# A change to a kernel

A Trainium2 kernel in Tile. Each change is traced through the code before it is run; then its result is given, and at the end why.

## The inputs

From the reference program:

~~~python
D_MODEL = 1024
BATCH = 1
SEQ = 512
DEPTH = 1
CHUNK = 64
Q_BLOCK = 128
GLA_HEADS = 4
GLA_DK = 64
GLA_DV = 128
GLA_LOWRANK = 16
GLA_TAU = 16.0
FOX_HEADS = 8
FOX_HD = 64
D_FF = 2816
CONV_W = 3
EPS = 1e-6
GLA_WIDTH = GLA_HEADS * GLA_DV
FOX_WIDTH = FOX_HEADS * FOX_HD
IN_SPLITS = (GLA_HEADS * GLA_DK, GLA_HEADS * GLA_DK, GLA_WIDTH, GLA_WIDTH, GLA_LOWRANK,
             FOX_WIDTH, FOX_WIDTH, FOX_WIDTH, FOX_HEADS, D_MODEL, D_MODEL)
IN_COLS = sum(IN_SPLITS)
IN_OFFSETS = tuple(int(v) for v in np.cumsum(IN_SPLITS)[:-1])
kernel_name = 'hybrid_gla_fox_convffn_block'
_drawn_inputs = setup_inputs
def setup_inputs(seed: int = 0) -> dict:
    key = jax.random.key(seed)
    ks = jax.random.split(key, 20)
    L = DEPTH
    nrm = jax.random.normal
    return {
        'x': nrm(ks[0], (BATCH, SEQ, D_MODEL), jnp.float32),
        'norm_mix_g': 1.0 + 0.02 * nrm(ks[1], (L, D_MODEL), jnp.float32),
        'w_in': nrm(ks[2], (L, D_MODEL, IN_COLS), jnp.float32) * D_MODEL ** -0.5,
        'gla_alpha_w2': nrm(ks[3], (L, GLA_LOWRANK, GLA_HEADS * GLA_DK), jnp.float32) * GLA_LOWRANK ** -0.5,
        'gla_alpha_b': 0.1 * nrm(ks[4], (L, GLA_HEADS * GLA_DK), jnp.float32),
        'gla_out_norm_g': 1.0 + 0.02 * nrm(ks[5], (L, GLA_WIDTH), jnp.float32),
        'fox_forget_b': 3.0 + nrm(ks[6], (L, FOX_HEADS), jnp.float32),
        'fox_q_norm_g': 1.0 + 0.02 * nrm(ks[7], (L, FOX_HD), jnp.float32),
        'fox_k_norm_g': 1.0 + 0.02 * nrm(ks[8], (L, FOX_HD), jnp.float32),
        'gate_b': 0.1 * nrm(ks[9], (L, 2, D_MODEL), jnp.float32),
        'w_gla_branch': nrm(ks[10], (L, GLA_WIDTH, D_MODEL), jnp.float32) * GLA_WIDTH ** -0.5,
        'w_fox_branch': nrm(ks[11], (L, FOX_WIDTH, D_MODEL), jnp.float32) * FOX_WIDTH ** -0.5,
        'w_out': nrm(ks[12], (L, D_MODEL, D_MODEL), jnp.float32) * D_MODEL ** -0.5,
        'norm_ffn_g': 1.0 + 0.02 * nrm(ks[13], (L, D_MODEL), jnp.float32),
        'w_up': nrm(ks[14], (L, D_MODEL, 2 * D_FF), jnp.float32) * D_MODEL ** -0.5,
        'conv_w': nrm(ks[15], (L, CONV_W, D_FF), jnp.float32) * CONV_W ** -0.5,
        'conv_b': 0.02 * nrm(ks[16], (L, D_FF), jnp.float32),
        'w_down': nrm(ks[17], (L, D_FF, D_MODEL), jnp.float32) * D_FF ** -0.5,
        'norm_final_g': 1.0 + 0.02 * nrm(ks[18], (D_MODEL,), jnp.float32),
    }
def setup_inputs(seed=0):
    import zlib
    import numpy as np
    out = dict(_drawn_inputs(seed))
    spreads = {}
    factors = {'norm_mix_g': 3.38,
     'gla_alpha_b': 3.805,
     'gla_out_norm_g': 8.0,
     'fox_q_norm_g': 8.0,
     'fox_k_norm_g': 8.0,
     'gate_b': 3.737,
     'norm_ffn_g': 11.284,
     'conv_b': 16.702,
     'norm_final_g': 8.444}
    for name, (base, spread) in spreads.items():
        noise = np.random.default_rng([zlib.crc32(name.encode()), seed]).standard_normal(out[name].shape)
        drawn = base * np.exp(spread * noise) if base else spread * noise
        out[name] = __import__('jax').numpy.asarray(drawn.astype(out[name].dtype))
    for name, factor in factors.items():
        out[name] = (out[name] * factor).astype(out[name].dtype)
    return out
~~~

## The kernel

This version passes the check below. Parts that the changes do not touch are left out, as marked.

~~~python
from contextlib import ExitStack
import concourse.bass as bass
import concourse.tile as tile
from concourse import mybir
from concourse._compat import with_exitstack
from concourse.masks import make_identity
F32 = mybir.dt.float32
F32R = mybir.dt.float32r
BF16 = mybir.dt.bfloat16
I32 = mybir.dt.int32
AF = mybir.ActivationFunctionType
ALU = mybir.AluOpType
AX = mybir.AxisListType
PSUM = bass.MemoryType.PSUM
P = 128
T = 512
NT = T // P
D = 1024
KD = D // P
DFF = 2816
NF = DFF // P
CH = 64
NC = T // CH
GH, GDK, GDV, GLR = 4, 64, 128, 16
FH, FD = 8, 64
EPS = 1e-6
TAU = 16.0
C_MIX, C_FFN, C_AB, C_OG, C_GB, C_CW, C_CB, C_FB, C_QG, C_KG = 0, 8, 16, 18, 22, 38, 104, 126, 127, 128
NPP = 129
H = T // 2
KB = NF // 2
NPB = (KB + 1) // 2
NTAIL = 5
NSPARE = 4
# ... lines 35 to 52 stand in the diff
NRAW = 2
NW = 3
NCL = 2
NSS = (NF - NCL) // 2
WIDE = range(1, NSS - 1)
PRELOADED = 2
# ... lines 59 to 75 stand in the diff
def hybrid_kernel(ctx: ExitStack, tc, xT, xt, wp, wu, wd, wf, wn, pp, aw2, fing, out):
    nc = tc.nc
    mm = nc.tensor.matmul
    cpool = ctx.enter_context(tc.tile_pool(name="cpool", bufs=1))
    wpool = ctx.enter_context(tc.tile_pool(name="wpool", bufs=1))
    banks_of = {}
    es_ps = []
    def psum(keep=0, **tags):
        while len(es_ps) > keep:
            es_ps.pop().close()
        for tag, bufs in tags.items():
            es_ps.append(ExitStack())
            banks_of[tag] = es_ps[-1].enter_context(
                tc.tile_pool(name="ps_" + tag, bufs=bufs, space=PSUM, reuse_waits="tile")
# ... lines 90 to 92 left out
    def pmm():
        return bank("mm")
# ... lines 95 to 100 left out
    dpool = ctx.enter_context(tc.tile_pool(name="dpool", bufs=1, space=bass.MemoryType.DRAM))
    wsum = [dpool.tile([P, KB * 512], F32, name=f"wsum{i}") for i in range(4)]
    b11, b12, b21, b22 = (wd[i] for i in range(4))
    down_blocks = [b11, wsum[0], wsum[1], b21, wsum[2], b22, wsum[3]]
    copies_at, adds_at = {}, {}
    def parts_at(at, found, todo):
        parts = [(i, b, slice(j * 1024, min((j + 1) * 1024, KB * 512))) for i, b in todo for j in range(NPB)]
# ... lines 108 to 128 stand in the diff
        nonlocal rotation
# ... lines 130 to 139 stand in the diff
                fresh(o11[HELD.index(c)])
    for p in OUT[1:]:
        for r in range(2):
            new, before, place = {
                2: (o21, None, "raw"), 3: (o22, None, "rawz"), 7: (o12, 3, None), 5: (o12, None, "zr"),
                6: (o22, 5, None), 4: (o21, 6, None),
            }[p]
            at_out[p, r] = len(recipes)
            recipes.append((new[r], at_out[before, r] if before else None, 1024, place))
    recipes += [(w, None, 1024, "raw" if i > 1 else "rawz") for i, w in enumerate(wps[n_out + 8 :])]
    steps = sorted((7 * g + at, g, p) for g in range(NSS) for p, at in SLOT.items())
    steps = [(g, p) for _, g, p in steps]
    NPLAIN = len(recipes)
    at_step = {}
    def place_of(g, b):
        return f"raw{2 * (g % 2) + (b + g // 2) % 2}"
    last_places = ["raw", place_of(NSS, 0), place_of(NSS, 1), "raw", place_of(NSS + 1, 0), place_of(NSS + 1, 1)]
    last_pieces = []
    for b in down_blocks:
        for i in range(NPB):
            m = min(1024, KB * 512 - i * 1024)
            last_pieces.append((b[:, i * 1024 : i * 1024 + m], None, m, last_places[len(last_pieces) % 6]))
    NP = len(recipes) + len(steps) + len(last_pieces)
    at_last = []
    for g, p in steps:
        u11, u12, u21, u22 = (wu[i][:, g * 1024 : (g + 1) * 1024] for i in range(4))
        new, before, place = {
            1: (u11, None, "raw"), 2: (u21, None, "raw"), 3: (u22, None, place_of(g, 1)), 7: (u12, 3, None),
            5: (u12, None, place_of(g, 0)), 6: (u22, 5, None), 4: (u21, 6, None),
        }[p]
        at_step[g, p] = len(recipes)
        recipes.append((new, at_step[g, before] if before else None, 1024, place))
        if g == NSS - 1 and p in EARLY:
            at_last.append(len(recipes))
            recipes.append(last_pieces[len(at_last) - 1])
    for r in last_pieces[len(at_last) :]:
        at_last.append(len(recipes))
        recipes.append(r)
    then = {}
# ... lines 179 to 192 stand in the diff
        if g + 1 < NSS:
            if g > 0:
                behind(at_step[g, 2], "sum", at_step[g + 1, 5], at_step[g + 1, 1])
            behind(at_step[g, 1], "load", at_step[g + 1, 1])
            behind(at_step[g, 2], "load", at_step[g + 1, 2])
        if g + 2 < NSS:
            behind(at_step[g, 7], "load", at_step[g + 2, 5])
            behind(at_step[g, 4], "load", at_step[g + 2, 3])
    behind(NPLAIN - 2, "load", at_step[0, 1])
    behind(NPLAIN - 1, "load", at_step[0, 2])
# ... lines 203 to 208 stand in the diff
    def load_raw(n):
        new, _, m, place = recipes[n]
        if n < KD:
            raws[n] = slabs[n]
        elif place in raw_pools:
            raws[n] = raw_pools[place].tile([P, 1024], F32, tag=place, name=place, bufs=NRAW)
        else:
            raws[n] = rawx_pool[0].tile([P, 1024], F32, tag=place, name="rawx")
        for c in (slice(0, WF // 2), slice(WF // 2, WF)) if n == 0 else (slice(0, m),):
            last_load[:] = [nc.sync.dma_start(raws[n][:, c], new[:, c])]
    def load_ahead(n):
        for i in range(n, min(NPLAIN, n + 2 * NRAW)):
            if i not in raws and recipes[i][1] is None:
                load_raw(i)
    def split_next():
# ... lines 224 to 226 left out
        raw, m = raws[n], recipes[n][2]
        if n in spare:
            hi, lo = spare[n]()
        else:
            hi = wpool.tile([P, 1024], F32R, tag="wh", name="wh", bufs=NW)
            lo = wpool.tile([P, 1024], F32R, tag="wl", name="wl", bufs=NW)
        if n < KD:
            if n > 0:
                copied[:] = [nc.scalar.copy(out=hi[:, :WF], in_=raw)]
                copied.append(nc.vector.tensor_sub(out=lo[:, :WF], in0=raw, in1=hi[:, :WF].bitcast(F32)))
# ... lines 237 to 267 left out
    def piece(ahead=NW):
        n = taken[0]
        taken[0] += 1
        split_to(n + ahead + sum(i in spare for i in range(n, n + ahead)))
        return splits[n]
    def mm3(ps, ah, al, bh, bl, start, stop, **k):
        mm(ps, lhsT=ah, rhs=bh, start=start, stop=False, **k)
        mm(ps, lhsT=ah, rhs=bl, start=False, stop=False, **k)
        mm(ps, lhsT=al, rhs=bh, start=False, stop=stop, **k)
    def feature_tile(ps, w, xh, xl, w0=0, nk=KD, m=P):
        wh, wl = w
# ... lines 279 to 281 left out
    def token_group(xh, xl, done, n_pieces=4, per=2, n_ax=0):
        banks = []
        last = n_pieces * per - 1
        for i in range(n_pieces):
            wh, wl = piece()
            for tt in range(NT):
                if i == 0:
                    banks.append(pax() if tt < n_ax else pmm())
                t = slice(tt * P, (tt + 1) * P)
                for j in range(per):
                    k = i * per + j
                    c = slice(j * 512, (j + 1) * 512)
                    mm3(banks[tt], xh[k][:, t], xl[k][:, t], wh[:, c], wl[:, c], k == 0, k == last)
                if k == last:
                    done(tt, banks[tt])
                yield
# ... lines 298 to 307 left out
        for _ in range(3):
# ... lines 309 to 312 left out
    for _ in range(NWARM):
# ... lines 314 to 317 left out
    ident = cpool.tile([P, P], F32, name="ident")
# ... lines 319 to 324 left out
    def col(c, rows=P):
        return ppt[:rows, c : c + 1]
# ... lines 327 to 337 left out
    rt = cpool.tile([P, NT], F32, name="rt")
    rb = cpool.tile([P, T], F32, name="rb")
    cpool.tile([P, 80], F32, name="padc")
    def rms_of_sum(s, dst_t, dst_b, pool, tag, between=lambda: None):
        ps = pax()
        for tt in range(NT):
# ... lines 344 to 348 left out
        ps = pax()
        for tt in range(NT):
# ... lines 351 to 354 left out
        nc.scalar.copy(out=dst_b, in_=ps)
        return last
    work = []
    def fill(n=1 << 30):
        while n > 0 and work:
            try:
                next(work[0])
                n -= 1
            except StopIteration:
                work.pop(0)
# ... lines 365 to 368 left out
    xh, xl = (
# ... lines 370 to 373 left out
    zpool = es_z.enter_context(tc.tile_pool(name="zpool", bufs=1, side="right"))
    ogr = [zpool.tile([P, T], F32, tag="og", name=f"ogr{h}", bufs=GH) for h in range(GH)]
    zpool.tile([P, 120], F32, name="padz")
    raw_pools["rawz"] = es_z.enter_context(tc.tile_pool(name="rawz", bufs=1, side="right"))
    es_q = ExitStack()
    qpool = es_q.enter_context(tc.tile_pool(name="qpool", bufs=1))
    qf = qpool.tile([P, NT, 512], F32, name="qf")
    kf = qpool.tile([P, NT, 512], F32, name="kf")
    vf = qpool.tile([P, NT, 512], F32, name="vf")
# ... lines 383 to 387 left out
    gpool = raw_pools["rawp"] = es_g.enter_context(tc.tile_pool(name="gpool", bufs=1))
# ... lines 389 to 398 left out
    def first_product(k, i):
        wh, wl = splits[k]
# ... lines 401 to 426 left out
    for k in range(KD):
# ... lines 428 to 441 left out
        else:
            sq = gpool.tile([P, T], F32, tag="sq", name="sq", bufs=2)
# ... lines 444 to 465 left out
    aw2s = gpool.tile([88, 2 * P], F32R, name="aw2s")
    nc.gpsimd.memset(aw2s.bitcast(F32), 0.0)
    nc.scalar.copy(out=aw2s[0:24], in_=aw2t)
    nc.scalar.copy(out=aw2s[64:88], in_=aw2t)
    nc.vector.tensor_sub(out=aw2s[32:56], in0=aw2t, in1=aw2s[0:24].bitcast(F32))
    gls = gpool.tile([88, T], F32R, name="gls")
    ready = nc.gpsimd.tensor_copy(out=tick, in_=xl[KD - 1][:, 0:1].bitcast(F32))
    with tc.issue_after(ready.ins):
        nc.gpsimd.memset(gls.bitcast(F32), 0.0)
    gqs = cpool.tile([P, 1], F32, name="gqs")
    with tc.issue_after(low.ins):
# ... lines 477 to 483 stand in the diff
    work += [token_group(xh, xl, put_v, n_ax=2)]
    rms_of_sum(ssum, rt, rb, cpool, "r1", between=lambda: last_first(range(4)))
    nc.vector.tensor_mul(out=fg, in0=fg, in1=rb[:24])
    nc.scalar.copy(out=gls[0:24], in_=fg)
    nc.scalar.copy(out=gls[32:56], in_=fg)
    nc.vector.tensor_sub(out=gls[64:88], in0=fg, in1=gls[0:24].bitcast(F32))
    kg = gpool.tile([P, 2, T], F32, tag="kg", name="kg")
    qg = gpool.tile([P, 2, T], F32, tag="qg", name="qg")
    for ps, dst in zip(first, (kg[:, 0, :], kg[:, 1, :], qg[:, 0, :], qg[:, 1, :])):
        nc.vector.tensor_mul(out=dst, in0=ps, in1=rb)
    fill(4)
    tz = gpool.tile([P, 2, T], F32, tag="tz", name="tz")
    mz = gpool.tile([P, 2, T], F32, tag="mz", name="mz")
    ft8, fm8 = (gpool.tile([P, T], F32, tag=tag, name=tag) for tag in ("ft", "fm"))
    ft, fm = ft8[:FH], fm8[:FH]
    for j in range(2):
        pz = pax()
        mm(pz, lhsT=aw2s[:, j * P : (j + 1) * P], rhs=gls, start=True, stop=True)
        nc.scalar.activation(out=tz[:, j, :], in_=pz, func=AF.Abs, bias=col(C_AB + j))
        nc.vector.tensor_scalar(
            out=mz[:, j, :], in0=pz, scalar1=col(C_AB + j), scalar2=0.0, op0=ALU.add, op1=ALU.min
        )
    nc.scalar.activation(out=ft, in_=fg[:FH], func=AF.Abs, bias=col(C_FB, FH))
    nc.vector.tensor_scalar(out=fm, in0=fg[:FH], scalar1=col(C_FB, FH), scalar2=0.0, op0=ALU.add, op1=ALU.min)
    nc.scalar.activation(out=tz, in_=tz, func=AF.Exp, scale=-1.0)
    nc.scalar.activation(out=ft, in_=ft, func=AF.Exp, scale=-1.0)
# ... lines 510 to 534 left out
    nc.vector.tensor_sub(out=mzc, in0=bzc[:, :, CH - 1 : CH].broadcast_to([P, 2 * NC, CH]), in1=bzc)
    nc.scalar.activation(out=e1, in_=bz, func=AF.Exp, scale=1.0 / TAU)
    nc.scalar.activation(out=e2, in_=bz, func=AF.Exp, scale=-1.0 / TAU)
    nc.scalar.activation(out=dec.unsqueeze(2), in_=bzc[:, :, CH - 1 : CH], func=AF.Exp, scale=1.0 / TAU)
    e3 = mz
    nc.scalar.activation(out=e3, in_=mz, func=AF.Exp, scale=1.0 / TAU)
    fill()
# ... lines 542 to 545 left out
    nc.vector.scalar_tensor_tensor(out=e1, in0=qg, scalar=GDK ** -0.5, in1=e1, op0=ALU.mult, op1=ALU.mult)
    qe = e1
    nrt = gpool.tile([P, NT], F32, name="nrt")
    nc.vector.tensor_scalar_mul(out=nrt, in0=rt, scalar1=-1.0)
    def squares(dst, ssq, tt):
        sq = gpool.tile([P, 512], F32, tag="fsq", name="fsq", bufs=1)
        nc.scalar.activation(out=sq, in_=dst[:, tt, :], func=AF.Square)
        nc.vector.tensor_reduce(
            out=ssq[:, tt, :], in_=sq.rearrange("p (h d) -> p h d", d=FD), axis=AX.X, op=ALU.add
        )
    def qk_norm(dst, ssq, tts):
        n = len(tts) * FH
        rq = gpool.tile([P, NT * FH], F32, tag="rq", name="rq", bufs=2)[:, :n]
        rsqrt_mean(rq, ssq[:, tts[0] : tts[-1] + 1].rearrange("p a b -> p (a b)"), n, 1.0 / FD, gpool, f"rq{n}")
        for i, tt in enumerate(tts):
            d3 = dst[:, tt, :].rearrange("p (h d) -> p h d", d=FD)
# ... lines 562 to 574 stand in the diff
    h11, h12, h21, h22 = (xin[j][:, :, i * H : (i + 1) * H] for i in range(2) for j in range(2))
    sources = {5: h22, 7: h21, 6: h11, 3: h12}
    pair_ops = {}
    def pair_sums(u, after):
        with tc.issue_after(after.ins):
# ... lines 580 to 582 left out
            else:
                for out, a, b in ((h11, h22, h11), (h12, h12, h11)):
                    nc.vector.scalar_tensor_tensor(
                        out=out, in0=a, scalar=-1.0, in1=b, op0=ALU.mult, op1=ALU.subtract
                    )
    lows_left = []
    def pair_split(p, after, tag, tag_low=None):
        hi = gpool.tile([P, K2, H], F32R, tag=tag, name="h" + tag)
        if tag_low is not None:
            lo = gpool.tile([P, K2, H], F32R, tag=tag_low, name="l" + tag_low)
        else:
            if not lows_left:
                lows = gpool.tile([P, K2, T], F32R, tag="x2", name="lx2")
                lows_left.extend(lows[:, :, i * H : (i + 1) * H] for i in range(2))
            lo = lows_left.pop()
        nc.scalar.copy(out=hi, in_=sources[p])
        with tc.issue_after(after.ins):
            nc.vector.tensor_sub(out=lo, in0=sources[p], in1=hi.bitcast(F32))
        pair_ops[p] = (hi, lo)
    def pair_operand(p, k, t):
        if p in pair_ops:
            return (a[:, k, t] for a in pair_ops[p])
# ... lines 605 to 612 stand in the diff
            new = p in (5, 1, 6)
            wh, wl = piece()
            for t2 in range(2):
                if r == 0 and new:
                    banks.setdefault(name, []).append(pmm())
                ps = banks[name][t2]
                t = slice(t2 * P, (t2 + 1) * P)
                for j in range(2):
                    c = slice(j * 512, (j + 1) * 512)
                    ah, al = pair_operand(p, 2 * r + j, t)
                    mm3(
                        ps, ah, al, wh[:, c], wl[:, c], new and r == j == 0, r == j == 1,
# ... lines 625 to 662 stand in the diff
        pt = pax()
# ... lines 664 to 670 stand in the diff
    for i in range(4):
        tag = ("ft", "fm", "sc2", "sc3")[i]
        sc = gpool.tile([P, 4, P], F32, tag=tag, name=tag)
        with tc.issue_after(ready.ins):
# ... lines 675 to 681 stand in the diff
            t = slice(tt * P, (tt + 1) * P)
            c = slice((2 * (tt % 2) + j) * P, (2 * (tt % 2) + j + 1) * P)
# ... lines 684 to 690 stand in the diff
        pair_sums(u, last_dve)
    pair_split(5, last_dve, "tz", "mz")
    pkv = [pax() for _ in range(NT)]
    def chunk_kv(c, j):
        i = 2 * (c // 2 % 2) + j
        return pkv[c // 4 * 2 + c % 2][:, i * GDV : (i + 1) * GDV]
    for tt in range(NT):
        for j in range(2):
            for par in range(2):
                for c in range(2 * tt, min(2 * tt + 2, NC - 1)):
                    r = slice(c % 2 * CH, (c % 2 + 1) * CH)
                    mm(
                        chunk_kv(c, j)[par * CH : (par + 1) * CH],
                        lhsT=kdt[r, tt, j, par * CH : (par + 1) * CH],
                        rhs=vg[r, tt, (2 * j + par) * GDV : (2 * j + par + 1) * GDV],
# ... lines 706 to 712 stand in the diff
                    last_dve = nc.vector.tensor_copy(out=prev[:, j, 1, :], in_=chunk_kv(c, j))
                else:
                    last_dve = nc.vector.scalar_tensor_tensor(
                        out=prev[:, j, c + 1, :], in0=prev[:, j, c, :], scalar=dec[:, j * NC + c : j * NC + c + 1],
                        in1=chunk_kv(c, j), op0=ALU.mult, op1=ALU.add,
# ... lines 718 to 738 stand in the diff
    quarters = [(t2, j, slice((2 * t2 + j) * GDV, (2 * t2 + j + 1) * GDV)) for t2 in range(2) for j in range(2)]
    for u in range(2):
        for par in range(2):
            for t2, j, c in quarters:
                h = 2 * j + par
                mm(
                    obs[u][par][:, c], lhsT=scs[2 * u + par][:, 2 * t2 + j, :],
                    rhs=vg[:, 2 * u + t2, h * GDV : (h + 1) * GDV],
                    start=(t2 == j == 0), stop=False, skip_group_check=True,
                )
    for u in range(2):
        for t2, j, c in quarters:
            for par in range(2):
                r = slice(par * CH, (par + 1) * CH)
                for cp in range(2):
                    ck = 2 * (2 * u + t2) + cp
                    mm(
                        obs[u][par][cp * CH : (cp + 1) * CH, c], lhsT=qe[r, j, ck * CH : (ck + 1) * CH],
                        rhs=prev[r, j, ck, :], start=False, stop=True, skip_group_check=True,
                    )
    for u in range(2):
        for par in range(2):
            for t2, j, c in quarters:
                junk = gpool.tile([P, GDV], F32, tag="gjunk", name="gjunk", bufs=2)
                nc.scalar.activation(
                    out=junk, in_=obs[u][par][:, c], func=AF.Square, accum_out=gssq[:, u, par, t2, j : j + 1]
                )
# ... lines 766 to 774 stand in the diff
    oth, otl = ([opool.tile([P, T], F32R, tag="ot", name=f"ot{c}{i}", bufs=2 * GH) for i in range(GH)] for c in "hl")
# ... lines 776 to 793 stand in the diff
        pk = bank("lg")
        for tt in range(NT):
            nc.tensor.transpose(pk[:, tt * P : (tt + 1) * P], kf[:, tt, pair * P : (pair + 1) * P], ident)
        kh, kl = (fpool.tile([P, T], F32R, tag=tag, name=tag, bufs=2) for tag in ("kh", "kl"))
        nc.scalar.copy(out=kh, in_=pk)
        nc.vector.tensor_sub(out=kl, in0=pk, in1=kh.bitcast(F32))
        qk[pair] = [kh, kl]
    def prepare_q(pair):
        pq = bank("lg")
        for tt in range(NT):
            nc.tensor.transpose(pq[:, tt * P : (tt + 1) * P], qf[:, tt, pair * P : (pair + 1) * P], ident)
        qh, ql = (fpool.tile([P, T], F32R, tag=tag, name=tag, bufs=2) for tag in ("qh", "ql"))
        nc.scalar.activation(out=qh, in_=pq, func=AF.Copy, scale=gqs)
        nc.vector.scalar_tensor_tensor(
            out=ql, in0=pq, scalar=gqs, in1=qh.bitcast(F32), op0=ALU.mult, op1=ALU.subtract
        )
        qk[pair] += [qh, ql]
    def prepare_v(h):
        hd = slice(h * FD, (h + 1) * FD)
        v2 = vs[h] = fpool.tile([P, NT, 2, FD], F32R, tag="v2", name="v2", bufs=2)
        nc.scalar.copy(out=v2[:, :, 0, :], in_=vf[:, :, hd])
        nc.vector.tensor_sub(out=v2[:, :, 1, :], in0=vf[:, :, hd], in1=v2[:, :, 0, :].bitcast(F32))
    last_copy = []
    probs, pts = {}, {}
    def logits(pair, qbs):
        kh, kl, qh, ql = qk[pair]
# ... lines 820 to 848 left out
    def transposed(h, qbs):
        pr = probs.pop((h, qbs))
        pt = bank("pt")
# ... lines 852 to 864 left out
    def values(h):
        v2 = vs[h]
# ... lines 867 to 885 left out
        nc.scalar.copy(out=ol, in_=po[other])
# ... lines 887 to 891 left out
        nc.scalar.copy(out=oth[pair], in_=o)
# ... lines 893 to 920 left out
    fill()
# ... lines 922 to 924 left out
    x2pool = ctx.enter_context(tc.tile_pool(name="x2pool", bufs=1, reuse_waits="tile"))
    held_place = x2pool.tile([P, 2 * KB * H], F32R, tag="act2", name="held")
    for r in range(2):
        spare[at_out[1, r]] = lambda r=r: tuple(
            held_place[:, (2 * r + i) * 1024 : (2 * r + i + 1) * 1024] for i in range(2)
        )
    x2d = dpool.tile([P, NT, D], F32, name="x2d")
    es_b = ExitStack()
    bpool = es_b.enter_context(tc.tile_pool(name="bpool", bufs=1, reuse_waits="tile"))
    ogh = [bpool.tile([P, T], F32R, name=f"ogh{i}") for i in range(GH)]
    ogl = []
    def operand(n, m=H, halves="hl"):
        ts = [bpool.tile([P, KD // 2, m], F32R, name=f"o{c}{n}") for c in halves]
        return [[t[:, k] for k in range(KD // 2)] for t in ts]
    o1, o7, o3, o65, o24 = operand(1), operand(7), operand(3), operand(65, T), operand(24, T, "h")
    o24.append([])
    oops = {1: (o1, 0), 7: (o7, 0), 3: (o3, 0), 6: (o65, 0), 5: (o65, H), 2: (o24, 0), 4: (o24, H)}
    def halve(o, k, src):
        nc.scalar.copy(out=o[0][k], in_=src)
        nc.vector.tensor_sub(out=o[1][k], in0=src, in1=o[0][k].bitcast(F32))
    def minus_sum(out, a, b):
        nc.vector.scalar_tensor_tensor(out=out, in0=a, scalar=-1.0, in1=b, op0=ALU.mult, op1=ALU.subtract)
# ... lines 947 to 971 stand in the diff
        pf = pmm()
        feature_tile(pf, w, oth, otl, w0=GH, nk=GH)
        z = zf[c]
        sigmoid(zg[c], zg[c], bias=col(C_GB + c))
        last_sigmoid = sigmoid(z, z, bias=col(C_GB + KD + c))
        nc.vector.tensor_mul(out=zg[c], in0=pg, in1=zg[c])
        nc.vector.tensor_mul(out=z, in0=pf, in1=z)
        if c < KD // 2:
            y = zg[c]
            nc.gpsimd.tensor_add(out=y, in0=z, in1=y)
            halve(o1, c, y[:, :H])
            s = bpool.tile([P, T], F32, tag="sg", name="s", bufs=2)[:, :H]
            nc.vector.tensor_sub(out=s, in0=y[:, :H], in1=y[:, H:])
            halve(o7, c, s)
        else:
            k = c - KD // 2
            nc.gpsimd.tensor_add(out=z, in0=z, in1=zg[c])
            y = zg[k]
# ... lines 990 to 992 left out
            s = bpool.tile([P, T], F32, tag="sg", name="s", bufs=2)[:, :H]
            minus_sum(s, z[:, :H], y[:, :H])
            halve(o3, k, s)
            o24[1].append(gtpool.tile([P, T], F32R, tag="zg", name=f"ol{c}", bufs=KD))
            halve(o24, k, z)
        if c in HELD:
            held.append(piece())
    x2 = [[opool.tile([P, T], F32, tag="ot", name="x2t", bufs=2 * GH) for _ in range(2)] for _ in range(NT)]
    for tt, j in ((2, 1), (3, 1), (0, 0), (1, 0), (2, 0), (3, 0), (0, 1), (1, 1)):
        nc.scalar.dma_start(x2[tt][j], xt[tt * P : (tt + 1) * P, j * T : (j + 1) * T])
    xs = x2pool.tile([P, 2 * KB * H], F32, tag="act2", name="xs")[:, : KD * T].rearrange("p (k t) -> p k t", t=T)
    x2h, x2l = xh, xl
    ssq = cpool.tile([P, NT, 2], F32, name="ssq")
    def out_product(p, accs, rs=(0, 1), first=True):
        (oh, ol), t0 = oops[p]
        for r in rs:
            wh, wl = held[r] if p == 1 else piece()
            for t2 in range(2):
                t = slice(t0 + t2 * P, t0 + (t2 + 1) * P)
                for j in range(2):
                    k = 2 * r + j
                    c = slice(j * 512, (j + 1) * 512)
                    mm3(
                        accs[t2], oh[k][:, t], ol[k][:, t], wh[:, c], wl[:, c], first and k == 0, k == KD // 2 - 1,
                        skip_group_check=not first,
                    )
    def finish_block(i, j, accs, op):
# ... lines 1020 to 1026 stand in the diff
        for k in ks:
            nc.scalar.copy(out=x2h[k][:, t], in_=xs[:, k, t])
            nc.vector.tensor_sub(out=x2l[k][:, t], in0=xs[:, k, t], in1=x2h[k][:, t].bitcast(F32))
    def transpose_half(i):
        t = slice(i * H, (i + 1) * H)
        for k in range(0, KD // 2, 2):
            pt = pax()
            for a in range(2):
                for t2 in range(2):
                    nc.tensor.transpose(
                        pt[:, (2 * a + t2) * P : (2 * a + t2 + 1) * P], x2[2 * i + t2][0][:, (k + a) * P : (k + a + 1) * P],
                        ident,
                    )
            for a in range(2):
                nc.scalar.activation(
                    out=xs[:, k + a, t], in_=pt[:, a * H : (a + 1) * H], func=AF.Copy, scale=col(C_FFN + k + a)
                )
            x2k = [x[:, : 4 * T].rearrange("p (k t) -> p k t", t=T)[:, k : k + 2, t] for x in xab]
            nc.scalar.copy(out=x2k[0], in_=xs[:, k : k + 2, t])
            nc.vector.tensor_sub(out=x2k[1], in0=xs[:, k : k + 2, t], in1=x2k[0].bitcast(F32))
    later_banks = []
    def transpose_later(i):
        for k in range(KD // 2, KD):
            if i == 0:
                later_banks.append(pax())
            pt = later_banks[k - KD // 2]
# ... lines 1053 to 1060 left out
        for t2 in range(2):
# ... lines 1062 to 1066 left out
    for t2 in range(2):
        ox.append(bpool.tile([P, T], F32, tag="sg", name="ox", bufs=2))
        nc.scalar.copy(out=ox[t2], in_=accy[t2])
    accz = [pmm(), pmm()]
    out_product(5, accz)
    for t2 in range(2):
# ... lines 1073 to 1104 left out
    npool = ctx.enter_context(tc.tile_pool(name="npool", bufs=1, reuse_waits="tile"))
# ... lines 1106 to 1118 left out
    KH = KD // 2
# ... lines 1120 to 1125 left out
    def split_x(p, src, after=None):
# ... lines 1127 to 1163 left out
        nc.scalar.copy(out=ops[i][0][:, k], in_=src[:, k])
# ... lines 1165 to 1190 left out
    def plain_gelus():
        t0 = npool.tile([P, 2, T], F32, tag="t0", name="t0")
# ... lines 1193 to 1210 left out
    def up_product(ps, p, first):
        wh, wl = piece()
# ... lines 1213 to 1220 left out
    def wide_product(ps, p, first):
        wh, wl = piece()
        cols = [(i, k, slice((i * KH + k) * P, (i * KH + k + 1) * P)) for i in range(2) for k in range(KH)]
# ... lines 1224 to 1230 left out
    def joint(g, ps, out=None, tag="joint3"):
        if out is None or g in WIDE:
# ... lines 1233 to 1242 left out
    def down(ps, p, piece_no, ws, t2, c0=0, n=512, first=True):
        t = slice(t2 * P, (t2 + 1) * P)
        wh, wl = ws
# ... lines 1246 to 1261 left out
        for t2 in range(2):
# ... lines 1263 to 1269 left out
    for n, (g, p) in enumerate(steps):
# ... lines 1271 to 1283 left out
        ps = st[name]
# ... lines 1285 to 1301 left out
        elif p == 7:
            minus_sum(ap[:, :, H + 2 : T + 2], halves(ps), st[5])
            t0 = st["t0"] = npool.tile([P, 2, T], F32, tag="t0", name="t0")
            for i in range(2):
                convolve(f + i, i, t0)
        elif p == 4:
            t0 = st["t0"]
# ... lines 1309 to 1318 left out
        for j, k, _ in parts_of(f):
# ... lines 1320 to 1329 left out
    places = []
    def place():
# ... lines 1332 to 1336 left out
    def residual(ps, tt, c0, n, end=False, op=nc.vector.tensor_add):
# ... lines 1338 to 1340 left out
        junk = npool.tile([P, 2, T], F32, tag="t0", name="t0")[:, 0]
# ... lines 1342 to 1348 left out
        if tt in sums:
# ... lines 1350 to 1366 left out
    def end_rsqrt(y, ps, tt):
        junk = npool.tile([P, 2, T], F32, tag="t0", name="t0")[:, 0]
# ... lines 1369 to 1378 left out
    def store(tt, ps=None):
# ... lines 1380 to 1389 left out
    def add(ps, t2, i, j, op=nc.vector.tensor_sub, c=slice(0, 512)):
# ... lines 1391 to 1400 left out
    left = range(len(EARLY), NPB)
# ... lines 1402 to 1405 left out
    for t2 in range(2):
# ... lines 1407 to 1409 left out
    for t2 in range(2):
        add(acc2[t2], t2, 1, 1)
    product(2, acc1, first=False)
    for t2 in range(2):
# ... lines 1414 to 1417 left out
    for t2 in range(2):
        residual(acc3[t2], t2, 0, 512)
    product(4, acc1, first=False)
    for t2 in range(2):
        residual(acc1[t2], 2 + t2, 512, 512, op=nc.vector.tensor_sub)
    product(5, acc2, first=False)
    for t2 in range(2):
        residual(acc2[t2], t2, 512, 512, op=nc.vector.tensor_sub)
        store(t2)
    end = pmm()
# ... lines 1428 to 1430 left out
    for i in range(NPB - NTAIL):
        ws = piece()
        for t2 in range(2):
            for ps, c0, n in groups[t2]:
                down(ps, 6, i, ws, t2, c0, n, first=False)
    last = [piece() for _ in range(NTAIL)]
    for t2 in range(2):
        for ps, c0, n in groups[t2]:
            for i, ws in enumerate(last):
                down(ps, 6, NPB - NTAIL + i, ws, t2, c0, n, first=False)
            if ps is not end:
                residual(ps[:, c0 : c0 + n], 2 + t2, c0, n, end=(t2 == 1))
        store(2 + t2, end[:, ends] if t2 == 1 else None)
OFF = dict(gq=0, gk=256, gv=512, gr=1024, glr=1536, fq=1552, fk=2064, fv=2576, ff=3088, gg=3096, gf=4120)
def _layout(inputs):
    import numpy as np
    a = {k: np.asarray(v) for k, v in inputs.items()}
    w_in = a["w_in"][0]
    def by_feature(w, c):
        return w[:, c * P : (c + 1) * P].reshape(-1, P, P).transpose(1, 0, 2).reshape(P, -1)
    def by_token(w, i):
        return w[i * 256 : (i + 1) * 256].reshape(2, P, 512).transpose(1, 0, 2).reshape(P, 1024)
# ... lines 1453 to 1467 stand in the diff
    for j in range(2):
        ps += [by_token(a["w_out"][0][:, j * 512 : (j + 1) * 512], i) for i in range(4)]
    for f in range(NCL):
        ps += [by_feature(a["w_up"][0], f), by_feature(a["w_up"][0], NF + f)]
    w_up = a["w_up"][0].reshape(2, KD // 2, P, 2, NF, P)[:, :, :, ::-1, NCL:].reshape(2, KD // 2, P, 2, NSS, 2, P)
# ... lines 1473 to 1475 left out
    wf[:, :, 0:256] = cols("gk", 256).reshape(KD, P, 256)
    wf[:, :, 256:512] = cols("gq", 256).reshape(KD, P, 256)
    wn = np.zeros((P, KD, WN), np.float32)
    wn[:, :, :FH] = cols("ff", FH).reshape(KD, P, FH).transpose(1, 0, 2)
    wn[:, :, FH : FH + GLR] = cols("glr", GLR).reshape(KD, P, GLR).transpose(1, 0, 2)
    aw2 = np.zeros((FH + GLR, 2 * P), np.float32)
    aw2[FH:] = a["gla_alpha_w2"][0]
# ... lines 1483 to 1489 left out
    column(C_OG, a["gla_out_norm_g"])
# ... lines 1491 to 1493 left out
    pp[:FH, C_FB] = a["fox_forget_b"][0]
# ... lines 1495 to 1525 left out
~~~

## The check

Each version is built for the chip and then run in the instruction-level simulator with its race detector on. The run must end, and the outputs must be finite and agree with the reference within bounds. A version can fail by a data race, a semaphore race, a deadlock, NaN or inf, wrong values, a read of memory that it has not written, or a refusal by the build. The simulator fills memory that was never written with NaN and refuses most reads of bytes that still belong to an earlier tile. Tile gives a tile its slot at its first write; tiles of one tag take their slots in the order in which the code first writes them, while other ready work may be reordered; a deadlock over slots is found when the kernel is built.

## Change 1, to the kernel above

~~~diff
--- before.py
+++ after.py
@@ -35,18 +35,18 @@
 QBS = ((0, 1), (2,), (3,))
 FRONT = (4, 4)
 RUNS = (
-    (6, "k1", 2, "t0", 6, "t1"),
-    (7, "t2", 4, "v0", 3, "t3"),
-    (6, "k2", 2, "t4", 6, "t5"),
-    (6, "v1", 1, "t6", 3, "k3", 4, "t7"),
-    (7, "t8", 4, "v2", 3, "t9"),
-    (8, "t10", 6, "t11", 4, "v3"),
+    (6, "k1", 2, "t0", 5, "t1"),
+    (7, "t2", 3, "v0", 3, "t3"),
+    (6, "k2", 2, "t4", 5, "t5"),
+    (6, "v1", 1, "t6", 3, "k3", 3, "t7"),
+    (7, "t8", 3, "v2", 3, "t9"),
+    (8, "t10", 5, "t11", 2, "v3"),
 )
 FIRST = (
     ((0, 0), (1, 0), (0, 2), (1, 2), (2, 0), (3, 0), (0, 1), (1, 1), (2, 1), (3, 1), (2, 2), (3, 2)),
     tuple((i, j) for j in range(3) for i in range(4)),
 )
-GAHEAD = 2
+NEARLY = 4
 NWARM = 10
 WF = 4 * P
 WN = 32
@@ -59,17 +59,13 @@
 SUMS_AT = 6
 SLOT = {1: -1, 5: 0, 2: 2, 3: 4, 6: 5, 7: 8, 4: 10}
 EARLY = (6, 7)
-COPY_AT = [10 + i for i in range(24)]
-ADD_AT = [32 + i if i < 10 else 42 + (i - 10) * 20 // 14 for i in range(24)]
+COPY_AT = [8 + i * 2 // 3 for i in range(18)] + [44 + 2 * i for i in range(6)]
+ADD_AT = [44 + i for i in range(12)] + [56 + i * 3 // 2 for i in range(6)]
+LATE_ADDS = 6
 OUT = (1, 5, 2, 3, 6, 7, 4)
 HELD = (3, 4)
-OSUM = (1, 3)
+OSUM = (4, 5)
 PAIR = ((5, 0), (5, 1), (1, 0), (1, 1), (3, 0), (3, 1), (6, 0), (6, 1), (2, 0), (7, 0), (7, 1), (2, 1), (4, 0), (4, 1))
-def c_of_piece(i):
-    order = []
-    for c in range(-GAHEAD, KD):
-        order += ([None] if c + GAHEAD < KD else []) + ([c] if c >= 0 else [])
-    return order[i] if i >= 0 else None
 def wp_pieces(wp):
     return [wp[i] for i in range(wp.shape[0])]
 @with_exitstack
@@ -108,21 +104,26 @@
         for n, part in zip(at, parts):
             found.setdefault(n, []).append(part)
     parts_at(COPY_AT, copies_at, ((0, b12), (2, b22), (1, b22), (3, b21)))
-    parts_at(ADD_AT, adds_at, ((0, b11), (2, b12), (1, wsum[0]), (3, wsum[1])))
+    parts_at(ADD_AT, adds_at, ((0, b11), (2, b12), (1, wsum[0])))
     recipes = [(wf[n], None, WF, None) for n in range(KD)]
     wps = wp_pieces(wp)
     recipes += [(w, None, 1024, "raw" if i < 2 else "rawz") for i, w in enumerate(wps[:8])]
-    at_pair = {}
-    for p, r in PAIR:
-        k11, k21, k12, k22 = (wps[i + r] for i in (12, 14, 8, 10))
-        new, before, place = {
-            1: (k11, None, "rawz"), 2: (k21, None, "rawz"), 3: (k22, None, "rawp"), 7: (k12, 3, None),
-            5: (k12, None, "raw"), 6: (k22, 5, None), 4: (k21, 6, None),
-        }[p]
-        at_pair[p, r] = len(recipes)
-        recipes.append((new, at_pair[before, r] if before else None, 1024, place))
+    def pair_recipes(a, b, places):
+        at = {}
+        for p, r in PAIR:
+            k11, k21, k12, k22 = (wps[i + r] for i in (a, a + 2, b, b + 2))
+            new, before, place = {
+                1: (k11, None, places[0]), 2: (k21, None, places[0]), 3: (k22, None, places[1]), 7: (k12, 3, None),
+                5: (k12, None, places[2]), 6: (k22, 5, None), 4: (k21, 6, None),
+            }[p]
+            at[p, r] = len(recipes)
+            recipes.append((new, at[before, r] if before else None, 1024, place))
+        return at
+    at_kv = pair_recipes(16, 12, ("rawz", "rawp", "raw"))
+    at_qr = pair_recipes(20, 8, ("rawz", "raw", "rawp"))
     at_out = {}
-    n_out = 16 + GH + 3 * KD
+    n_gate = 24
+    n_out = n_gate + 3 * KD - NEARLY
     o11, o21, o12, o22 = (wps[n_out + 2 * i : n_out + 2 * i + 2] for i in range(4))
     rotation = 0
     def fresh(w):
@@ -130,10 +131,10 @@
         recipes.append((w, None, 1024, "raw" if rotation % 4 > 1 else "rawz"))
         rotation += 1
     at_branch = {}
-    for i, w in enumerate(wps[16:n_out]):
+    for i, w in enumerate(wps[n_gate:n_out]):
         fresh(w)
-        c = c_of_piece(i - GH - KD)
-        if c is not None:
+        c = i - (2 * KD - NEARLY)
+        if c >= 0:
             at_branch[c] = len(recipes) - 1
             if c in HELD:
                 at_out[1, HELD.index(c)] = len(recipes)
@@ -179,14 +180,17 @@
     def behind(n, *what):
         then.setdefault(n, []).append(what)
     for r in range(2):
-        behind(KD + 1, "load", at_pair[5, r])
-        behind(KD + 3 + r, "sum", at_pair[5, r], at_pair[1, r])
-        for p, q in ((5, 6), (3, 7), (6, 4)):
-            behind(at_pair[p, r], "add", at_pair[q, r])
+        behind(KD + 1, "load", at_kv[5, r])
+        behind(KD + 3 + r, "sum", at_kv[5, r], at_kv[1, r])
+        behind(at_kv[7, r], "load", at_qr[5, r])
+        behind(at_kv[2, 1] + r, "sum", at_qr[5, r], at_qr[1, r])
+        for at in (at_kv, at_qr):
+            for p, q in ((5, 6), (3, 7), (6, 4)):
+                behind(at[p, r], "add", at[q, r])
         for p, q in ((5, 6), (3, 7), (6, 4)):
             behind(at_out[p, r], "add", at_out[q, r])
-        behind(at_branch[OSUM[0] + r], "load", at_out[5, r])
-        behind(at_branch[OSUM[1] + r], "sum", at_out[5, r], at_out[1, r])
+        behind(at_branch[OSUM[0] + 2 * r], "load", at_out[5, r])
+        behind(at_branch[OSUM[1] + 2 * r], "sum", at_out[5, r], at_out[1, r])
     for g in range(NSS):
         for p, q in ((5, 6), (3, 7), (6, 4)):
             behind(at_step[g, p], "add", at_step[g, q])
@@ -203,6 +207,7 @@
     freed = [at_step[NSS - g, p] for g, p in ((1, 1), (2, 7), (2, 4), (1, 2), (1, 7), (1, 4))] + at_last
     for n, i in zip(freed, at_last):
         behind(n, "load", i)
+    parts_at([at_last[1 + i] for i in range(LATE_ADDS)], adds_at, ((3, wsum[1]),))
     raws, splits, taken, first_copy, after_first, copied, last_load = {}, [], [0], [], [], [], []
     spare, last_split = {}, []
     rawx_pool, raw_pools = [], {"raw": wpool}
@@ -477,7 +482,8 @@
         nc.vector.scalar_tensor_tensor(
             out=gqs, in0=col(C_QG), scalar=FD ** -0.5, in1=col(C_KG), op0=ALU.mult, op1=ALU.mult
         )
-    vg = gpool.tile([P, NT, 512], F32, name="vg")
+    vg = gpool.tile([P, NT, 512], F32, tag="vg", name="vg")
+    early = dpool.tile([P, NEARLY, T], F32, name="early")
     last_v = []
     def put_v(tt, ps):
         last_v[:] = [nc.scalar.activation(out=vg[:, tt, :], in_=ps, func=AF.Copy, scale=rt[:, tt : tt + 1])]
@@ -562,13 +568,20 @@
             nc.vector.tensor_mul(
                 out=d3, in0=d3, in1=rq[:, i * FH : (i + 1) * FH].unsqueeze(2).broadcast_to([P, FH, FD])
             )
-    def fox_q():
-        ssq = gpool.tile([P, NT, FH], F32, name="qssq")
-        def done(tt, ps):
-            nc.scalar.activation(out=qf[:, tt, :], in_=ps, func=AF.Copy, scale=rt[:, tt : tt + 1])
-            squares(qf, ssq, tt)
-        yield from token_group(xh, xl, done)
-        qk_norm(qf, ssq, range(NT))
+    def gate_tile(put):
+        ps = pmm()
+        wh, wl = piece()
+        for k in range(KD):
+            c = slice(k * P, (k + 1) * P)
+            mm3(ps, wh[:, c], wl[:, c], xh[k], xl[k], k == 0, k == KD - 1)
+            yield
+        put(ps)
+    def put_early(i):
+        def put(ps):
+            z = gpool.tile([P, T], F32, tag="sq", name="early", bufs=2)
+            nc.vector.tensor_mul(out=z, in0=ps, in1=rb)
+            nc.sync.dma_start(early[:, i], z)
+        return put
     for k in range(KD):
         with tc.issue_after(last_v[0].ins):
             nc.scalar.activation(out=xrs[k], in_=xrs[k], func=AF.Copy, scale=col(C_MIX + k))
@@ -605,8 +618,7 @@
         i, j = {1: (0, 0), 2: (0, 1), 4: (1, 1)}[p]
         t = slice(i * H + t.start, i * H + t.stop)
         return xh[j * K2 + k][:, t], xl[j * K2 + k][:, t]
-    def fox_kv():
-        ssq = gpool.tile([P, NT, FH], F32, name="kssq")
+    def pair_stage(ssq, left, right, final=lambda tt: None):
         banks = {}
         for p, r in PAIR:
             name = {5: "z", 3: "z", 1: "x", 2: "x", 6: "y", 7: "y", 4: "y"}[p]
@@ -625,38 +637,41 @@
                         skip_group_check=not new,
                     )
                 if r == 1:
-                    pair_done(p, t2, ps, ssq)
+                    pair_done(p, t2, ps, ssq, left, right, final)
                 yield
-    def pair_done(p, t2, ps, ssq):
+    def pair_done(p, t2, ps, ssq, left, right, final):
         def scaled(out, tt):
             nc.scalar.activation(out=out, in_=ps, func=AF.Copy, scale=rt[:, tt : tt + 1])
         def minus(tt):
             nc.vector.scalar_tensor_tensor(
-                out=kf[:, tt], in0=ps, scalar=nrt[:, tt : tt + 1], in1=kf[:, tt], op0=ALU.mult, op1=ALU.subtract
+                out=left[:, tt], in0=ps, scalar=nrt[:, tt : tt + 1], in1=left[:, tt], op0=ALU.mult, op1=ALU.subtract
             )
-            squares(kf, ssq, tt)
+            squares(left, ssq, tt)
             if t2 == 1:
-                qk_norm(kf, ssq, range(tt - 1, tt + 1))
+                qk_norm(left, ssq, range(tt - 1, tt + 1))
         if p == 5:
-            scaled(kf[:, 2 + t2], 2 + t2)
+            scaled(left[:, 2 + t2], 2 + t2)
         elif p == 1:
-            nc.scalar.copy(out=vf[:, 2 + t2], in_=ps)
+            nc.scalar.copy(out=right[:, 2 + t2], in_=ps)
         elif p == 3:
-            scaled(kf[:, t2], t2)
+            scaled(left[:, t2], t2)
         elif p == 6:
-            nc.vector.tensor_add(out=ps, in0=ps, in1=vf[:, 2 + t2])
+            nc.vector.tensor_add(out=ps, in0=ps, in1=right[:, 2 + t2])
             minus(t2)
         elif p == 2:
-            scaled(vf[:, t2], t2)
+            scaled(right[:, t2], t2)
+            final(t2)
         elif p == 7:
             minus(2 + t2)
         else:
-            scaled(vf[:, 2 + t2], 2 + t2)
+            scaled(right[:, 2 + t2], 2 + t2)
+            final(2 + t2)
     for qb in range(NT):
         for h in range(2):
             load_cb(h, qb)
-    work += [fox_q(), fox_kv()]
-    fill(4)
+    qssq, kssq = (gpool.tile([P, NT, FH], F32, name=f"{c}ssq") for c in "qk")
+    work += [gate_tile(put_early(i)) for i in range(NEARLY)] + [pair_stage(kssq, kf, vf)]
+    fill(8)
     gpool.tile([P, 72], F32, name="padg")
     kdt = gpool.tile([P, NT, 2, P], F32, name="kdt")
     for j in range(2):
@@ -664,7 +679,7 @@
         for tt in range(NT):
             nc.tensor.transpose(pt[:, tt * P : (tt + 1) * P], kd[:, j, tt * P : (tt + 1) * P], ident)
         nc.scalar.copy(out=kdt[:, :, j, :], in_=pt.rearrange("p (t c) -> p t c", c=P))
-    prev = gpool.tile([P, 2, NC, GDV], F32, name="prev")
+    prev = gpool.tile([P, 2, NC, GDV], F32, tag="prev", name="prev")
     with tc.issue_after(ready.ins):
         nc.gpsimd.memset(prev[:, :, 0, :], 0.0)
     scs = []
@@ -675,7 +690,7 @@
             nc.gpsimd.memset(sc, 0.0)
         scs.append(sc)
     gmi = gmask.bitcast(I32).unsqueeze(1).broadcast_to([P, 4, P])
-    fill(2)
+    fill(4)
     psc = [pax() for _ in range(4)]
     for tt in range(NT):
         for j in range(2):
@@ -684,7 +699,7 @@
             for par in range(2):
                 r = slice(par * CH, (par + 1) * CH)
                 mm(psc[tt // 2 * 2 + par][:, c], lhsT=ke[r, j, t], rhs=qe[r, j, t], start=True, stop=True)
-    fill(4)
+    fill(8)
     for sc, ps in zip(scs, psc):
         last_dve = nc.vector.copy_predicated(sc, gmi, ps.rearrange("p (a l) -> p a l", l=P))
     for u in range(2):
@@ -706,7 +721,7 @@
                         start=True, stop=True,
                     )
     for tt in range(NT):
-        fill(2)
+        fill(4 if tt < NT - 1 else 2)
         for c in range(2 * tt, min(2 * tt + 2, NC - 1)):
             for j in range(2):
                 if c == 0:
@@ -718,21 +733,25 @@
                     )
         if tt < NT - 1:
             pair_split((3, 6, 7)[tt], last_dve, ("qg", "kg", "fgs")[tt], ("e2", None, None)[tt])
-    def normalise(u, obs):
+    def silu(tt):
+        sg = gpool.tile([P, 512], F32, tag="sq", name="sg", bufs=2)
+        nc.scalar.activation(out=sg, in_=gz[:, tt], func=AF.Sigmoid)
+        nc.gpsimd.tensor_mul(out=sg, in0=gz[:, tt], in1=sg)
+        nc.vector.tensor_mul(out=ons[:, tt], in0=ons[:, tt], in1=sg)
+    def transpose_heads(u):
         for par in range(2):
-            on = gpool.tile([P, 4, GDV], F32, tag="sq", name="on", bufs=2)
-            nc.vector.tensor_mul(
-                out=on, in0=obs[par].rearrange("p (a v) -> p a v", v=GDV),
-                in1=rg[:, u * 8 + par * 4 : u * 8 + par * 4 + 4].unsqueeze(2).broadcast_to([P, 4, GDV]),
-            )
-            fill(4)
             pt = pax()
-            for a in range(4):
-                nc.tensor.transpose(pt[:, a * P : (a + 1) * P], on[:, a, :], ident)
+            for t2 in range(2):
+                for j in range(2):
+                    a, h = 2 * t2 + j, 2 * j + par
+                    nc.tensor.transpose(
+                        pt[:, a * P : (a + 1) * P], ons[:, 2 * u + t2, h * GDV : (h + 1) * GDV], ident
+                    )
             for j in range(2):
-                nc.scalar.copy(
-                    out=ogr[2 * j + par][:, 2 * u * P : 2 * (u + 1) * P].rearrange("p (t l) -> p t l", l=P),
-                    in_=pt.rearrange("p (t j l) -> p t j l", j=2, l=P)[:, :, j, :],
+                h = 2 * j + par
+                nc.scalar.activation(
+                    out=ogr[h][:, 2 * u * P : 2 * (u + 1) * P].rearrange("p (t l) -> p t l", l=P),
+                    in_=pt.rearrange("p (t j l) -> p t j l", j=2, l=P)[:, :, j, :], func=AF.Copy, scale=col(C_OG + h),
                 )
     gssq = gpool.tile([P, 2, 2, 2, 2], F32, name="gssq")
     obs = [[pax(), pax()] for _ in range(2)]
@@ -766,9 +785,20 @@
         fill(4)
     rg = gpool.tile([P, 16], F32, name="rg")
     rsqrt_mean(rg, gssq.rearrange("p u a b c -> p (u a b c)"), 16, 1.0 / GDV, gpool, "rg")
+    ons = gpool.tile([P, NT, 512], F32, tag="prev", name="ons")
     for u in range(2):
-        normalise(u, obs[u])
+        for par in range(2):
+            g = u * 8 + par * 4
+            nc.vector.tensor_mul(
+                out=ons[:, 2 * u : 2 * u + 2].rearrange("p t (j e v) -> p t j e v", e=2, v=GDV)[:, :, :, par],
+                in0=obs[u][par].rearrange("p (t j v) -> p t j v", j=2, v=GDV),
+                in1=rg[:, g : g + 4].rearrange("p (t j) -> p t j", j=2).unsqueeze(3).broadcast_to([P, 2, 2, GDV]),
+            )
+    gz = gpool.tile([P, NT, 512], F32, tag="vg", name="gz")
+    work += [pair_stage(qssq, qf, gz, silu)]
     fill()
+    for u in range(2):
+        transpose_heads(u)
     es_g.close()
     es_f = ExitStack()
     opool = es_z.enter_context(tc.tile_pool(name="opool", bufs=1, side="right", reuse_waits="tile"))
@@ -776,18 +806,14 @@
     fpool = es_f.enter_context(tc.tile_pool(name="fpool", bufs=1, reuse_waits="tile"))
     gtpool = es_z.enter_context(tc.tile_pool(name="gtpool", bufs=1, side="right", reuse_waits="tile"))
     zrs = [gtpool.tile([P, 2 * T], F32, tag="zr", name="zr", bufs=2) for _ in range(GH // 2)]
-    zr = [zrs[i // 2][:, i % 2 * T : (i % 2 + 1) * T] for i in range(GH)]
     raw_pools["zr"] = gtpool
-    zg = [gtpool.tile([P, T], F32, tag="zg", name=f"zg{i}", bufs=KD) for i in range(KD)]
-    def gate_tile(z):
-        ps = pmm()
-        wh, wl = piece()
-        for k in range(KD):
-            c = slice(k * P, (k + 1) * P)
-            mm3(ps, wh[:, c], wl[:, c], xh[k], xl[k], k == 0, k == KD - 1)
-            yield
-        nc.vector.tensor_mul(out=z, in0=ps, in1=rb)
-    gates = [gate_tile(z) for z in zr + zg]
+    zs = [gtpool.tile([P, T], F32, tag="zg", name=f"zg{i}", bufs=KD) for i in range(KD)]
+    zg = {NEARLY + i: zs[i] for i in range(4)}
+    zf = {i: zrs[i // 2][:, i % 2 * T : (i % 2 + 1) * T] for i in range(4)}
+    zf.update({4 + i: zs[4 + i] for i in range(4)})
+    def put_in(z):
+        return lambda ps: nc.vector.tensor_mul(out=z, in0=ps, in1=rb)
+    gates = [gate_tile(put_in(z)) for z in [zg[c] for c in range(NEARLY, KD)] + [zf[c] for c in range(KD)]]
     psum(mm=2, lg=4, pt=2)
     qk, vs = {}, {}
     def prepare_k(pair):
@@ -947,25 +973,15 @@
     def sigmoid(z, out, **k):
         with tc.issue_after(last_copy[0].ins):
             return nc.scalar.activation(out=out, in_=z, func=AF.Sigmoid, **k)
+    for i in range(NEARLY):
+        zg[i] = bpool.tile([P, T], F32, tag="zd", name="zd", bufs=NEARLY)
+        nc.sync.dma_start(zg[i], early[:, i])
     for h in range(GH):
-        sg = bpool.tile([P, T], F32, tag="sg", name="sg", bufs=2)
-        sigmoid(zr[h], sg)
-        nc.gpsimd.tensor_mul(out=zr[h], in0=zr[h], in1=sg)
-        nc.vector.scalar_tensor_tensor(
-            out=zr[h], in0=ogr[h], scalar=col(C_OG + h), in1=zr[h], op0=ALU.mult, op1=ALU.mult
-        )
-        nc.scalar.copy(out=ogh[h], in_=zr[h])
+        nc.scalar.copy(out=ogh[h], in_=ogr[h])
         ogl.append(zpool.tile([P, T], F32R, tag="og", name=f"ogl{h}", bufs=GH))
-        nc.vector.tensor_sub(out=ogl[h], in0=zr[h], in1=ogh[h].bitcast(F32))
-    zf = {}
+        nc.vector.tensor_sub(out=ogl[h], in0=ogr[h], in1=ogh[h].bitcast(F32))
     held = []
-    for c in range(-GAHEAD, KD):
-        if c + GAHEAD < KD:
-            zf[c + GAHEAD] = bpool.tile([P, T], F32, tag="zf", name="zf", bufs=GAHEAD + 1)
-            for _ in gate_tile(zf[c + GAHEAD]):
-                pass
-        if c < 0:
-            continue
+    for c in range(KD):
         w = piece()
         pg = pmm()
         feature_tile(pg, w, ogh, ogl, nk=GH)
@@ -1020,7 +1036,7 @@
         for t2 in range(2):
             x = x2[2 * i + t2][j]
             op(out=x, in0=x, in1=accs[t2])
-            junk = bpool.tile([P, T], F32, tag="zf", name="junk", bufs=GAHEAD + 1)
+            junk = bpool.tile([P, T], F32, tag="zd", name="junk", bufs=NEARLY)
             nc.scalar.activation(out=junk, in_=x, func=AF.Square, accum_out=ssq[:, 2 * i + t2, j : j + 1])
             nc.scalar.dma_start(x2d[:, 2 * i + t2, j * T : (j + 1) * T], x)
     def x2_halves(ks, t):
@@ -1453,15 +1469,13 @@
     def cols(name, n):
         return w_in[:, OFF[name] : OFF[name] + n]
     ps = []
-    for name in ("gv", "fq", "fk", "fv"):
+    gg, gf = ([by_feature(cols(name, D), c) for c in range(KD)] for name in ("gg", "gf"))
+    for name in ("gv", "fq", "fk", "fv", "gr"):
         ps += [by_token(cols(name, 512), i) for i in range(4)]
-    ps += [by_feature(cols("gr", 512), c) for c in range(GH)]
-    ps += [by_feature(cols("gg", D), c) for c in range(KD)]
-    for c in range(-GAHEAD, KD):
-        if c + GAHEAD < KD:
-            ps.append(by_feature(cols("gf", D), c + GAHEAD))
-        if c < 0:
-            continue
+        if name == "gv":
+            ps += gg[:NEARLY]
+    ps += gg[NEARLY:] + gf
+    for c in range(KD):
         ps.append(
             np.concatenate([by_feature(a["w_gla_branch"][0], c), by_feature(a["w_fox_branch"][0], c)], axis=1)
         )
~~~

### Trace

1. The hunks in order.
 - Constants: `RUNS` fill counts, `NEARLY = 4`, new `COPY_AT`/`ADD_AT`, `LATE_ADDS`, `OSUM = (4, 5)`.
 - Recipes: `pair_recipes` is called twice (k/v, then q/r), `n_gate = 24`, and `at_branch` is renumbered.
 - Hooks: `behind` calls for `at_kv`, `at_qr` and `at_out`, plus late adds on `wsum[3]`.
 - gpool: tag "vg" shared by `vg` and `gz`, tag "prev" shared by `prev` and `ons`, and a DRAM tile `early`.
 - `gate_tile` moves up, `put_early` spills through tag "sq", and `pair_stage` takes left/right operands.
 - Fill counts change, and `silu` and `transpose_heads` replace `normalise`.
 - gtpool: `zs`, `zg` and `zf` are remapped onto tags "zr" and "zg".
 - bpool: tag "zf" (3 slots) becomes "zd" (4 slots). The loop over `h` no longer passes through `zr[h]`.
 - Layout: the piece order is rewritten.

2. Does the layout match the recipe indices? The pieces are gv 0-3, gg[:4] 4-7, fq 8-11, fk 12-15, fv 16-19, gr 20-23, gg[4:] 24-27, gf 28-35 and branch 36-43. `n_out = 24 + 24 - 4 = 44`. `pair_recipes(16, 12, ...)` takes fv right and fk left. `(20, 8, ...)` takes gr right and fq left. For the branches, `c = i - 12` and i=12 is wps[36]. They agree.

3. Raw slots for the second pair stage. `at_kv` covers 16-29 and `at_qr` covers 30-43. `at_kv[3,r]` (20, 21) holds both "rawp" slots and lives on as 25, 26 through "add". `behind(at_kv[7, r], "load", at_qr[5, r])` loads 30 and 31 after those splits. The sums follow at 27 and 28. `at_qr[3,r]` (34, 35) needs "raw", which 28 and 29 release first. Piece 43 is split before `es_g.close()`. The slots suffice.

4. Is `pair_ops[5]` present when the first k/v product runs? Four gate tiles yield 8 each, 32 in total. The fills before `pair_split(5, ...)` are 8+4+8 = 20. The fills in the `tt` loop are 4+4+4+2 = 14, reaching 34. So the first two k/v steps come in the last `fill(2)`, after splits 5, 3, 6 and 7. Tags tz, mz, qg, e2, kg, fgs and x2 are not taken again in the printed gpool code, so the q/r stage finds its operands intact.

5. `ons` and `gz`. `prev` is [P,2,8,128] and `ons` is [P,4,512], both 2048 floats. All matmuls reading `prev` and `vg` are written before the first writes of `ons` and `gz`. For the view `(j e v)` at `par`, head = 2j+par, matching `obs` quarter 2*t2+j and the `rg` column u*8+par*4+2*t2+j. `silu` runs after `scaled(right...)` at p=2 and p=4, covering all four token tiles. `tensor_mul` on gpsimd has SBUF operands only. `transpose_heads` puts feature v on partitions, so `scale=col(C_OG + h)` is the right gain. The algebra holds.

6. `early`. Each slice is written by `nc.sync.dma_start(early[:, i], z)` and read by `nc.sync.dma_start(zg[i], early[:, i])`. The queue does not order these two DMAs, a write and then a read of the same bytes, but `early` is a pool tile, so its read-after-write is tracked and gets a semaphore wait.

7. Down-weight sums. There are 24 copy parts for 24 positions, 18 add parts for 18 positions, and 6 late ones. wsum0 is added at 44-49, wsum2 at 50-55 and wsum1 from 56 (i*3//2 gives 56, 57, 59, 60, 62, 63). wsum3 is added at `at_last[1..6]`, long before its pieces are loaded, from `at_last[36]`. The code that consumes `adds_at` is left out.

8. The "zr" slots. `zf[0..1]` occupy `zrs[0]` and `zf[2..3]` occupy `zrs[1]`, in use through c=1 and c=3. Branch c=4 is recipe 61 and c=6 is 64; `at_out[5,0..1]` are 66 and 67. A look-ahead of `n + 2 * NRAW` from n=64 already covers 67, and the hook at 64 also asks to load 67. Whether the "load" handler skips a loaded piece is in left-out lines, so this stays open.

9. The "zg" tag. First writes are zs0..3 (zg 4-7), then zs4..7 (zf 4-7). At c=4 tile `ol4` takes the slot of zg[4], last read in a printed line by the add just before. c=5, 6 and 7 each find a free slot too. "zd": four tiles, with `junk` taking slots only after the loop. bpool grows by 2 KiB per partition; the total cannot be formed.

10. The "og" tag of zpool. `ogr = [zpool.tile([P, T], F32, tag="og", ..., bufs=GH) ...]` makes four tiles in four slots, all written by `transpose_heads`. The loop now reads:
`nc.scalar.copy(out=ogh[h], in_=ogr[h])`
`ogl.append(zpool.tile([P, T], F32R, tag="og", name=f"ogl{h}", bufs=GH))`
`nc.vector.tensor_sub(out=ogl[h], in0=ogr[h], in1=ogh[h].bitcast(F32))`
 Where does `ogl[0]` get a slot at its first write? That write is the `tensor_sub`, and it needs one of four slots held by ogr0..ogr3. ogr0 is released only when all its accessors are done, and this very `tensor_sub` is one through `in0=ogr[h]`.

11. Could another slot serve? ogr1 is read by the `tensor_sub` that first writes `ogl[1]`. Tiles of one tag are first written in code order, so that comes after `ogl[0]`. ogr2 and ogr3 stand the same way. No reordering of ready work helps, since none of the four can lose its last reader before `ogl[0]` has a slot.

12. What did the removed block do here? The old `scalar_tensor_tensor(out=zr[h], in0=ogr[h], ...)` was the last read of `ogr[h]`. The split then read `zr[h]`, so `ogl[h]` found ogr[h]'s slot free. With `zr` gone the split reads `ogr[h]` itself, and an instruction waits for its own completion. The cycle is ogl0's first write → slot of ogr0 → release of ogr0 → the same instruction.

13. Weighing. Step 10 is certain on every schedule and shows up when slots are assigned at build time. Step 8 is only possible and would likewise be a stall over slots. The 2 KiB in bpool is a small risk of refusal. The arithmetic looks right but would not be reached. The forecast is a deadlock over the "og" slots, reported while the kernel is built.

Verdict before the run: it deadlocks (chance of passing: 3 in 100).

### Result

The version deadlocked.

~~~text
DeadlockException: Deadlock detected!
Tile zr_3053 (needed by I-3054, InstDMACopy from kernel.py::223) is waiting for a slot of tag 'zr' (without tag= or offset=, a tile's tag is its name) of pool 'gtpool' (bufs=2); all of that tag's slots are held by zr_1693, zr_1694.
Tile ogl0_2944 (needed by I-2945, InstTensorTensor from kernel.py::982) is waiting for a slot of tag 'og' of pool 'zpool' (bufs=4); all of that tag's slots are held by ogr0_115, ogr1_116, ogr2_117, ogr3_118.
Tile wh_2998 (needed by I-3000, InstTensorCopy from kernel.py::249) is waiting for a slot of tag 'wh' (without tag= or offset=, a tile's tag is its name) of pool 'wpool' (bufs=3); all of that tag's slots are held by wh_2784, wh_2870, wh_2955.
Tile rawz_3055 (needed by I-3056, InstDMACopy from kernel.py::223) is waiting for a slot of tag 'rawz' (without tag= or offset=, a tile's tag is its name) of pool 'rawz' (bufs=2); all of that tag's slots are held by rawz_2876, rawz_3047.
Tile x2t_3348 (needed by I-3351, InstDMACopy from kernel.py::1018) is waiting for a slot of tag 'ot' of pool 'opool' (bufs=8); all of that tag's slots are held by oth0_1679, oth1_1680, oth2_1681, oth3_1682, otl0_1683, otl1_1684, otl2_1685, otl3_1686.
Tile raw_3151 (needed by I-3152, InstDMACopy from kernel.py::223) is waiting for a slot of tag 'raw' (without tag= or offset=, a tile's tag is its name) of pool 'wpool' (bufs=2); all of that tag's slots are held by raw_2696, raw_3004.
If the tiles on a line above must be live at the same time, raise bufs= for their tag or give some of them another tag.
  line 1536, in kernel: with tile.TileContext(nc) as tc:
~~~

## Trying a fix

Steps 10 to 12 found it: `ogl0_2944`, first written by I-2945, waits in `zpool` for `ogr0_115` to `ogr3_118`, bufs=4. The other message lines likely follow. A staged copy in the existing "sg" tag must be the last reader of `ogr[h]`.

~~~diff
--- before.py
+++ after.py
@@ -978,7 +978,9 @@
         nc.sync.dma_start(zg[i], early[:, i])
     for h in range(GH):
-        nc.scalar.copy(out=ogh[h], in_=ogr[h])
+        sg = bpool.tile([P, T], F32, tag="sg", name="sg", bufs=2)
+        nc.vector.tensor_copy(out=sg, in_=ogr[h])
+        nc.scalar.copy(out=ogh[h], in_=sg)
         ogl.append(zpool.tile([P, T], F32R, tag="og", name=f"ogl{h}", bufs=GH))
-        nc.vector.tensor_sub(out=ogl[h], in0=ogr[h], in1=ogh[h].bitcast(F32))
+        nc.vector.tensor_sub(out=ogl[h], in0=sg, in1=ogh[h].bitcast(F32))
     held = []
     for c in range(KD):
~~~

The float32 copy releases `ogr[h]` before `ogl[h]` needs its slot, and both halves come from the same staged values. "sg" already has two slots of this size in `bpool`, so no space is added; each is released by its own split before reuse. The `zr` wait should clear once `zf[0]` and `zf[1]` are read. Left-out load handling and the bank and space totals remain the risks, and they are smaller than the proven cycle. Chance of passing: 77 in 100.

The patched version passed the check.

The run confirms that the staged copy breaks the cycle and that nothing hidden behind it fails the check; the patched version was not run on a chip. The patch cures the fault for the check and keeps the whole change, at one more Vector copy per head. With two "sg" slots, the third head's copy waits for the first split. "must be the last reader" is too strong: a place for `ogl0` outside "og" would also do.

## Why change 1 failed

An output tile cannot take the slot of a tile that its own first writer reads: that slot is released only when the writer is done. The rule follows from the stated slot behaviour, and the message bears it out. Before the change the gain-and-gate product into `zr[h]` stood between `ogr[h]` and the split, so a slot came free in time.

On a chip. The build stops while the instructions are being ordered, so no program exists and nothing reaches a chip.

The trace in hindsight. The forecast was right, and steps 10 to 12 decided it. Recounts agree for `n_out` 44, recipes 16-29 and 30-43, `at_out[5,r]` at 66 and 67, and 20 + 14 = 34 fill steps against 32 gate yields.

Step 8 left the "zr" slots open on left-out lines. The patched version keeps those lines and builds, so that wait followed from the stall. The pass likewise answers the bpool growth of step 9 and the late adds of step 7, as far as the check goes. Step 6 took pool tiles in DRAM to be tracked; the passing run agrees with it in the simulator.

To carry over. When a change alters what a tile's first writer reads, as by removing an intermediate buffer, check whether that writer now reads an old tile of the same full tag. If every slot is held by a tile whose last use is that write or cannot run before it, the build deadlocks.
